# A change to a kernel

A Trainium2 kernel in raw Bass. Each change is traced through the code before it is run; then its result is given, and at the end why.

## The inputs

From the reference program:

~~~python
D_MODEL = 1024
BATCH = 1
SEQ = 128
DEPTH = 2
DEC_BATCH = 1
DEC_SEQ = 512
PAST_LEN = 128
GRID_W = 64
D_SSM = 1024
HEAD_DIM_SSM = 64
N_HEADS_SSM = D_SSM // HEAD_DIM_SSM
N_GROUPS_SSM = 4
D_STATE = 128
D_CONV = 5
SSD_CHUNK = 128
CONV_DIM = D_SSM + 2 * N_GROUPS_SSM * D_STATE
D_GMLP = 1024
N_GROUPS_GMLP = 8
GMLP_GROUP_DIM = D_GMLP // N_GROUPS_GMLP
GMLP_CHUNK = 128
IN_SIZES = (CONV_DIM, D_SSM, 2 * N_HEADS_SSM, D_GMLP, D_GMLP, D_GMLP, D_MODEL, D_MODEL)
D_IN = CONV_DIM + D_SSM + 2 * N_HEADS_SSM + 3 * D_GMLP + 2 * D_MODEL
EPS = 1e-6
kernel_name = 'hybrid_ssd_gmlp_diffusion_step'
_drawn_inputs = setup_inputs
def setup_inputs(seed: int = 0) -> dict:
    key = jax.random.key(seed)
    ks = jax.random.split(key, 24)
    nrm = jax.random.normal
    f32 = jnp.float32
    dt_lo = CONV_DIM + D_SSM
    dt_hi = dt_lo + 2 * N_HEADS_SSM
    w_in = nrm(ks[5], (DEPTH, D_MODEL, D_IN), f32) * D_MODEL ** -0.5
    w_in = w_in.at[:, :, dt_lo:dt_hi].multiply(0.1)
    dt_init = jnp.exp(jax.random.uniform(ks[8], (DEPTH, 2, N_HEADS_SSM), f32,
                                         np.log(1e-3), np.log(1e-1)))
    dt_bias = dt_init + jnp.log(-jnp.expm1(-dt_init))
    return {
        'x_prompt': nrm(ks[0], (BATCH, SEQ, D_MODEL), f32),
        'x_sample': nrm(ks[1], (DEC_BATCH, DEC_SEQ, D_MODEL), f32),
        'state_ssm': 0.5 * nrm(ks[2], (DEC_BATCH, DEPTH, 2, N_HEADS_SSM, HEAD_DIM_SSM, D_STATE), f32),
        'c': nrm(ks[3], (DEC_BATCH, D_MODEL), f32),
        'c_ctx': nrm(ks[4], (D_MODEL,), f32),
        'w_ada': nrm(ks[6], (DEPTH, D_MODEL, 3 * D_MODEL), f32) * 0.5 * D_MODEL ** -0.5,
        'b_ada': 0.01 * nrm(ks[7], (DEPTH, 3 * D_MODEL), f32),
        'norm_w': 1.0 + 0.1 * nrm(ks[9], (DEPTH, D_MODEL), f32),
        'w_in': w_in,
        'conv_w': nrm(ks[10], (DEPTH, D_CONV, CONV_DIM), f32) * D_CONV ** -0.5,
        'conv_b': 0.01 * nrm(ks[11], (DEPTH, CONV_DIM), f32),
        'dt_bias': dt_bias,
        'a_log': jnp.log(jax.random.uniform(ks[12], (DEPTH, 2, N_HEADS_SSM), f32, 1.0, 16.0)),
        'd_skip': 1.0 + 0.1 * nrm(ks[13], (DEPTH, N_HEADS_SSM), f32),
        'ssm_norm_w': 1.0 + 0.1 * nrm(ks[14], (DEPTH, D_SSM), f32),
        'w_out_m': nrm(ks[15], (DEPTH, D_SSM, D_MODEL), f32) * D_SSM ** -0.5,
        'sgu_ln_w': 1.0 + 0.1 * nrm(ks[16], (DEPTH, D_GMLP), f32),
        'sgu_ln_b': 0.1 * nrm(ks[17], (DEPTH, D_GMLP), f32),
        'w_sp': nrm(ks[18], (DEPTH, N_GROUPS_GMLP, GMLP_CHUNK, GMLP_CHUNK), f32) * GMLP_CHUNK ** -0.5,
        'b_sp': 1.0 + 0.1 * nrm(ks[19], (DEPTH, N_GROUPS_GMLP, GMLP_CHUNK), f32),
        'w_out_g': nrm(ks[20], (DEPTH, D_GMLP, D_MODEL), f32) * D_GMLP ** -0.5,
        'w_out': nrm(ks[21], (DEPTH, D_MODEL, D_MODEL), f32) * D_MODEL ** -0.5,
        'final_norm_w': 1.0 + 0.1 * nrm(ks[22], (D_MODEL,), f32),
    }
def setup_inputs(seed=0):
    import zlib
    import numpy as np
    out = dict(_drawn_inputs(seed))
    spreads = {}
    factors = {'conv_b': 2.886,
     'd_skip': 12.576,
     'sgu_ln_w': 5.518,
     'sgu_ln_b': 4.897,
     'b_sp': 5.325,
     'ssm_norm_w': 2.768}
    for name, (base, spread) in spreads.items():
        noise = np.random.default_rng([zlib.crc32(name.encode()), seed]).standard_normal(out[name].shape)
        drawn = base * np.exp(spread * noise) if base else spread * noise
        out[name] = __import__('jax').numpy.asarray(drawn.astype(out[name].dtype))
    for name, factor in factors.items():
        out[name] = (out[name] * factor).astype(out[name].dtype)
    return out
~~~

## The kernel

This version passes the check below. Parts that the changes do not touch are left out, as marked.

~~~python
from contextlib import ExitStack
import concourse.bass as bass
from concourse import mybir
P = 128
DEPTH, DM = 2, 1024
KC = DM // P
CTX, LAT = 128, 512
TOK = CTX + LAT
HALF = TOK // 2
GW, GH = 64, LAT // 64
NCH = TOK // P
NH, HD, NG = 16, 64, 4
HPG = NH // NG
GC = HPG * HD
# ... lines 15 to 42 left out
    for L in range(DEPTH):
# ... lines 44 to 75 left out
ALU = mybir.AluOpType
ACT = mybir.ActivationFunctionType
AXX = mybir.AxisListType.X
# ... lines 79 to 91 stand in the diff
B_AT = [divmod(8 * T_G + 6 * b, 8) for b in range(NU + 2)]
B_AT = [(T_G - 2, 4), (T_G - 1, 8)] + [(p, k + 1) for p, k in B_AT[2:]]
STANDS = sorted([(at, "a", n) for n, at in enumerate(A_AT)]
                + [(PBB_AT, "pbb", 0)]
                + [(at, "sp", n) for n, at in enumerate(SP_AT)] + [(at, "b", n) for n, at in enumerate(B_AT)])
def stands(p):
    return [(at[1], what, n) for at, what, n in STANDS if at[0] == p]
# ... lines 99 to 108 left out
def order_act():
    out = [(8 * (T_UZ + n + 1), "uz", n) for n in range(16)] + [(8 * (T_G + 2 * j + 1), "glg", j) for j in range(8)]
    out += [(8 * p + k + 0.5, what, n) for (p, k), what, n in STANDS if p > T_UZ and what in ("a", "b")]
    out += [(8 * 25 + 4, "store", 7), (8 * 27 + 4, "root", 0)] + [(8 * p + k + 5, "yghi", j) for j, (p, k) in enumerate(SP_AT)]
    return [(what, n) for at, what, n in sorted(out)]
# ... lines 114 to 124 stand in the diff
    return [(what, n) for at, what, n in sorted(out)]
class Chain:
    def __init__(self, eng, sem):
        self.eng, self.sem, self.n = eng, sem, 0
# ... lines 129 to 132 left out
    def wait(self, n=None):
# ... lines 134 to 137 left out
def build(nc, xT, wts, wada, cT, bada, normw, finalw, ssmw, convw, dtb, alog, dskip, lnw, lnb,
# ... lines 139 to 143 left out
    ex_dram = nc.dram_tensor("ex_dram", (DEPTH, NG, 2, HPG, TOK), F32, kind="Internal").ap()
# ... lines 145 to 150 left out
    def place(name, shape, at, dt=F32):
        return nc.alloc_sbuf_tensor_at(name, shape, dt, offset=at)
# ... lines 153 to 157 left out
    ACTB = KC * TOK * 4
# ... lines 159 to 171 left out
    r_uz = region(KC * (TOK + 2) * 4)
    p_lo = place("p_lo", [P, KC, TOK + 2], r_uz, F32R)
    uz = place("uz", [P, KC, TOK], r_uz)
    yg_lo = place("yg_lo", [P, KC, TOK], r_uz, F32R)
    mga = place("mga", [P, KC, TOK], r_uz)
# ... lines 177 to 179 left out
    x_tok = place("x_tok", [P, NCH, DM], r_x)
# ... lines 181 to 185 left out
    r_t = region(ACTB)
    ym_hi = place("ym_hi", [P, KC, TOK], r_t, F32R)
    raw = place("raw", [P, 2, PITCH], r_t)
    cv = place("cv", [P, 2, PITCH], r_t + 8 * PITCH)
    cvt = place("cvt", [P, PITCH], r_t + 16 * PITCH)
    xo = place("xo", [P, 2, PITCH], r_t + 20 * PITCH)
    scp = place("scp", [P, KC, 32], r_t + 20 * PITCH)
    dts = place("dts", [P, KC, 2, 32], r_t + 28 * PITCH)
    dmat = place("dmat", [P, 2, HPG, P], r_t)
    mmat = place("mmat", [P, 2, HPG, P], r_t + 8192)
# ... lines 196 to 202 stand in the diff
    r_wp = region(8 * DM)
    ada_st = place("ada_st", [P, 2, 2, 512], r_wp)
    ada_pre = place("ada_pre", [P, 4 * NF - 1, 2, 512], r_v)
    r_c = region(5 * TOK * 4)
    c_buf = [place(f"c_buf{i}", [P, TOK], r_c + i * TOK * 4) for i in range(5)]
# ... lines 208 to 214 stand in the diff
    ada_row = place("ada_row", [P, 2, 512], r_a1)
    ada_acc = [place(f"ada_acc{i}", [P, 2, 512], at) for i, at in enumerate((r_a0, r_a1))]
    st_at = [r_r + i * 4096 for i in range(5)] + [r_wp, r_wp + 4096, r_a0]
    states = [place(f"states{i}", [P, DM], at) for i, at in enumerate(st_at)]
    tm = place("tm", [P, NCH, 64], r_a1)
    ex = place("ex", [P, 4, NCH, NH], r_a1 + 1280)
    ncf = place("ncf", [P, NCH, NH], r_a1 + 2560)
    ebs = place("ebs", [P, NCH, NH], r_a1 + 2880)
# ... lines 223 to 228 stand in the diff
    tri = new("tri", [P, 2, P])
    maskb = new("maskb", [P, P])
    ident = new("ident", [P, P])
# ... lines 232 to 257 left out
    X = [ctx.enter_context(nc.psum_tensor(f"X{i}", [P, 512], F32)) for i in range(4)]
    def sem(name):
        return ctx.enter_context(nc.semaphore(name))
    w_landed = [sem("w_landed0"), sem("w_landed1")]
    w_split, tile_done, w_go = sem("w_split"), sem("tile_done"), sem("w_go")
    acc_free = [sem("acc_free0"), sem("acc_free1")]
# ... lines 264 to 276 left out
    dtu_ready, dtl_ready = sem("dtu_ready"), sem("dtl_ready")
    ea_ready, diag_ready, ea_mm = sem("ea_ready"), sem("diag_ready"), sem("ea_mm")
    tmT_ready, tm_ready, cum_mm = sem("tmT_ready"), sem("tm_ready"), sem("cum_mm")
    cum_stored, cum_in = sem("cum_stored"), [sem("cum_in0"), sem("cum_in1")]
# ... lines 281 to 287 stand in the diff
    m_ready, y_out = sem("m_ready"), sem("y_out")
    zt_ready = sem("zt_ready")
    pbb_mm, pbb_ready, sp_mm, sp_used = sem("pbb_mm"), sem("pbb_ready"), sem("sp_mm"), sem("sp_used")
    ya_ready, yghi_ready, yg_ready = sem("ya_ready"), sem("yghi_ready"), sem("yg_ready")
# ... lines 292 to 312 left out
    def f(ap):
        return ap.bitcast(F32)
# ... lines 315 to 332 left out
    def _(sp):
# ... lines 334 to 381 left out
        for t in range(2, DEPTH * NT):
# ... lines 383 to 397 left out
            if p == T_ZM + 1:
# ... lines 399 to 401 left out
                for i, k in enumerate((slice(0, KC // 2), slice(KC // 2, KC))):
# ... lines 403 to 411 left out
            for i in range(len(ADA_AT[L])):
                if p == (ADA_AT[L][i - 2] + 3 if i >= 2 else T_ZM + 3):
                    if i == 0:
                        sp.wait_ge(y_out, NU * (L + 1))
# ... lines 416 to 423 left out
    def _(pool):
# ... lines 425 to 446 left out
        def split_lo(slot, q, n):
            pool.wait_ge(s_pool, n)
            nc.gpsimd.tensor_tensor(quarter(w_lo, slot, q), quarter(w_st, slot, q), f(quarter(w_hi, slot, q)),
                                    ALU.subtract).then_inc(w_split, 1)
# ... lines 451 to 467 left out
    def _(pe):
        mm = nc.tensor.matmul
# ... lines 470 to 473 left out
        def v_tile(t, part, ready=None, hooks=()):
# ... lines 475 to 483 left out
            for i in range(VKS):
# ... lines 485 to 489 left out
                for c, out in outs:
# ... lines 491 to 497 left out
                    for n, (w, x) in enumerate(((w_hi, h_hi), (w_lo, h_hi), (w_hi, h_lo))):
                        last = mm(out.rearrange("p (t n) -> p t n", t=VT), x[:, k, P * c:P * (c + 1)],
# ... lines 500 to 507 left out
        def tile(t, hi, lo, ready=None, hooks=(), more=0, ks=KS):
            acc_ready(t)
            for n, k in enumerate(ks):
# ... lines 511 to 518 left out
        def chunk(t, k, hi, lo, ready=None, more=0):
            a, s, cols = acc_of(t), t % 2, slice(k * P, (k + 1) * P)
            split_in(t, k)
            for n, (w, x) in enumerate(((w_hi, hi), (w_lo, hi), (w_hi, lo))):
                if ready is not None and n != 1:
                    pe.wait_ge(ready[n // 2], 8 * ready[2] + k + 1)
                for hf in range(2):
                    n1 = HALF + hf * more
                    last = mm(a[:, hf, 0:n1], w[:, s, cols], x[:, k, hf * HALF:hf * HALF + n1],
                              start=(k == 0 and n == 0), stop=(k == KC - 1 and n == 2))
            return last
        def dt_part(L, half):
# ... lines 531 to 534 left out
            for hf, at, n, v in ((0, 0, CTX, 0), (0, CTX, HALF - CTX, 1), (1, 0, HALF, 1)):
                for j in range(DTG):
                    k = DTG * half + j
                    mm(a[32 * j:32 * j + 32, hf, at:at + n], dts[:, k, v, :], xr[:, k, hf * HALF + at:hf * HALF + at + n],
                       start=(half == 0 and at == 0), stop=(half == 1 and hf == 0 and at > 0))
        def dt_shift(L):
            a = acc_of(("dt", L))
            for k in range(KC):
                j = k % DTG
                last = mm(a[32 * j:32 * j + 32, 1, HALF:HALF + 2], dtw[:, k, :], mods[:, 3 * L, :, k],
# ... lines 545 to 561 left out
        def job_mm(n):
# ... lines 563 to 565 left out
            for b in range(4):
                last = mm(X[2][32 * b:32 * b + 32, 0:8].rearrange("p (v j) -> p v j", v=2), sel[:, :], sums[:, b, :, :],
                          start=True, stop=True)
            last.then_inc(ada_mm, 1)
        def keep_pace(n):
            for _ in range(n):
                mm(acc[0][:, 1, 0:2 * P], ident[:, :], tri[:, :, :].rearrange("p d n -> p (d n)"), start=True, stop=True)
        def first_mm(n, ks=range(KC)):
# ... lines 574 to 579 left out
            for k in ks:
# ... lines 581 to 583 left out
                last = mm(job_rows(n)[32 * j:32 * j + 32, :], scp[:, k, :], ada_first(at + k // 2)[:, k % 2, :],
# ... lines 585 to 587 left out
        def first_tp(n):
# ... lines 589 to 591 left out
            for j in range(4):
                last = mm(X[min(2 + n, 3)][:, 0:8].rearrange("p (v j) -> p j v", v=2)[:, j, :],
                          ada_row[:, n % 2, P * j:P * (j + 1)], sel[:, 0:2], start=True, stop=True)
            last.then_inc(ada_mm, 1)
        def stat_mm(n):
            pe.wait_ge(ssq_ready, n + 1)
            for c in range(NCH):
                last = mm(X[0][:, c:c + 1], ssq[:, P * c:P * (c + 1)], ones[:, 0:1], start=True, stop=True)
            last.then_inc(stat_ready, 1)
        def stat_part(n):
            pe.wait_ge(ssq_ready, n + 1)
            for c in range(NCH):
                last = mm(X[0][:, c:c + 1], ssq[:, P * c:P * (c + 1)], ones[:, 0:1], start=True, stop=True)
            last.then_inc(part_ready, 1)
        def stat_last(n):
            pe.wait_ge(part_out, n // 2)
            pe.wait_ge(sq_ready, 8 * n + KC)
            for c in range(NCH):
                last = mm(X[0][:, 8 + c:9 + c], c_buf[3][:, P * c:P * (c + 1)], ones[:, 0:1], start=True, stop=True)
            last.then_inc(stat_ready, 1)
        def last_tile(t, hi, lo):
            acc_ready(t)
            a, s = acc_of(t), t % 2
            for part, (c0, c1) in enumerate(LAST):
                rows = slice(P * c0, P * c1)
                for at, k in enumerate(KS):
# ... lines 618 to 620 left out
                    for n, (w, x) in enumerate(((w_hi, hi), (w_lo, hi), (w_hi, lo))):
                        last = mm(a[:, part, 0:P * (c1 - c0)], w[:, s, cols], x[:, k, rows],
# ... lines 623 to 632 left out
        def last_sums(part):
            pe.wait_ge(part_out, DEPTH)
            pe.wait_ge(sq_ready, 8 * 2 * DEPTH + KC + part)
            for c in range(*LAST[part]):
                last = mm(X[0][:, 8 + c:9 + c], c_buf[3][:, P * c:P * (c + 1)], ones[:, 0:1], start=True, stop=True)
# ... lines 638 to 650 left out
        def dt_transposes(L):
            pe.wait_ge(dtrow_ready, L + 1)
            for c in range(NCH):
                last = mm(X[2][:, 32 * c:32 * (c + 1)], c_buf[0][:, P * c:P * (c + 1)], sel[:, :],
                          start=True, stop=True)
            if L == 0:
                for v in range(2):
                    last = mm(X[2][:, 32 * (NCH + v):32 * (NCH + v + 1)], bsh[:, RAWT, v:v + 1].broadcast_to([P, P]),
                              sel[:, :], start=True, stop=True)
            last.then_inc(tmT_ready, 1)
            if L == 0:
                pe.wait_ge(diag_ready, 1)
                mm(X[3][:, 0:32 * DEPTH], ones[0:32, :], ea_diag[:, :, :].rearrange("p l h -> p (l h)"),
                   start=True, stop=True).then_inc(ea_mm, 1)
        def dt_cums2(L):
            pe.wait_ge(tm_ready, L + 1)
            pe.wait_ge(v_made, 2 * L + 1)
            mm(X[3][:, 0:80], tri[:, 0, :], tm[:, :, 32:48], start=True, stop=True)
            mm(X[3][:, 80:160], tri[:, 1, :], tm[:, :, 48:64], start=True, stop=True)
            mm(X[3][:, 160:320], ones[:, :], tm[:, :, 32:64], start=True, stop=True)
            for d in range(2):
                for c in range(NCH):
                    last = mm(xcols((X[2], X[3][:, 320:320 + P]), c)[32 * d:32 * d + NH, :],
                              tm[:, c, 32 + NH * d:32 + NH * (d + 1)], tri[:, d, :], start=True, stop=True)
            for c in range(NCH):
                last = mm(xcols((X[2], X[3][:, 320:320 + P]), c)[64:64 + NH, :],
                          tm[:, c, 32 + NH:32 + 2 * NH], maskb[:, :], start=True, stop=True)
            last.then_inc(cum_mm, 1)
        def a_burst(L, a):
# ... lines 680 to 693 stand in the diff
                if a == 0:
                    pe.wait_ge(v_made, 2 * (L + 1))
                nc.tensor.transpose(X[2][:, 0:P], bc[:, g, off:off + P], ident[:, :]).then_inc(bt_mm, 1)
        def b_burst(L, b):
            base = NU * L
            if b >= 4:
                pe.wait_ge(y_out, base + b - 3)
            if b >= 3 and b % 2 == 1:
                pe.wait_ge(m_ready, base + b - 1)
                for s, u in enumerate((b - 3, b - 2)):
                    c, g = B_UNITS[u]
                    for h in range(HPG):
                        i, e = divmod(h, 2)
                        last = mm(X[3][HD * e:HD * (e + 1), GC * s + P * i:GC * s + P * (i + 1)],
                                  x_tok[:, c, g * GC + h * HD:g * GC + (h + 1) * HD], mmat[:, s, h, :],
                                  start=True, stop=True)
            if b >= 2:
                u = b - 2
                c, g = B_UNITS[u]
                if u == HPG:
# ... lines 714 to 716 left out
                if c > 0:
                    cg = bc[:, 4 + g, off:off + P]
                    for d in range(2):
                        for i in range(2):
                            cols = slice(g * GC + P * i, g * GC + P * (i + 1))
                            last = mm(X[u % 2][:, d * GC + P * i:d * GC + P * (i + 1)],
                                      states[2 * (c - 1) + d][:, cols], cg, start=True, stop=True)
                if b >= NU:
                    last.then_inc(fbg_ready, 1)
            if b < NU:
                c, g = B_UNITS[b]
                off = chunk_off(c)
                if b == 0:
                    pe.wait_ge(s_out, NU * (L + 1))
                else:
                    pe.wait_ge(gm_ready, base + b)
                mm(X[2][:, 0:P], bc[:, g, off:off + P], bc[:, 4 + g, off:off + P],
                   start=True, stop=True).then_inc(fbg_ready, 1)
        def pbb_products(L):
            pe.wait_ge(wsp_in, 48 * (L + 1))
            pe.wait_ge(v_made, 2 * (L + 1))
            for i in range(2):
                last = mm(X[i][:, :], ones[:, :], wsp_sb[:, 4 * i:4 * i + 4, :].rearrange("p g n -> p (g n)"),
                          start=True, stop=True)
            last.then_inc(pbb_mm, 1)
        def spatial(L, g):
# ... lines 743 to 747 left out
            for c in range(NCH):
                last = mm(xcols((X[0], X[1]), c), v_tok[:, g, c, :], wsp_sb[:, g, :],
# ... lines 750 to 766 left out
        for L in range(DEPTH):
            T0 = L * NT
            h = (h_hi, h_lo)
            def stand(what, n):
                return lambda: {"a": lambda: a_burst(L, n),
                                "pbb": lambda: pbb_products(L),
                                "sp": lambda: spatial(L, n), "b": lambda: b_burst(L, n)}[what]()
            def within(p):
                return [(k, stand(what, n)) for k, what, n in stands(p)]
# ... lines 776 to 823 left out
    def _(act):
        own = Chain(act, s_act)
        A = nc.scalar.activation
# ... lines 827 to 837 left out
        def root(n):
            if n % 2 == 1 or n == 0:
                act.wait_ge(stat_ready, n + 1)
                A(rst[:, 0, :], X[0][:, 0:NCH], ACT.Sqrt, scale=1.0 / DM, bias=eps_sb[:, 0:1]).then_inc(root_ready, 1)
            else:
                act.wait_ge(sum_ready, n // 2)
                A(rst[:, 0, :], rst[:, 0, :], ACT.Sqrt, scale=1.0 / DM, bias=eps_sb[:, 0:1]).then_inc(root_ready, 1)
        def part_copy(n):
            act.wait_ge(part_ready, n // 2)
            A(rst[:, 0, :], X[0][:, 0:NCH], ACT.Copy).then_inc(part_out, 1)
        def rs_copy(n):
            act.wait_ge(rbc_ready, n + 1)
            A(c_buf[4][:, CTX:TOK], X[0][:, :], ACT.Copy)
            A(c_buf[4][:, 0:CTX], X[1][:, 0:P], ACT.Copy).then_inc(rs_ready, 1)
        def warm_root():
            own.link(A(warm[:, :], eps_sb[:, :], ACT.Sqrt))
        def square(n, k, src):
            if k >= 2:
                act.wait_ge(sq_used, sq_base(n) + k - 1)
            elif n > 0:
                act.wait_ge(stat_ready, n)
            A(c_buf[2 + k % 2][:, :], src, ACT.Square).then_inc(sq_ready, 1)
        def final_weight(k, rows):
            A(xr[:, k, rows], xr[:, k, rows], ACT.Copy, scale=finalw_sb[:, k:k + 1]).then_inc(fw_ready, 1)
        act.wait_ge(c_in, 16)
        A(sc[:, 0, :, :], c_sb[:, :, :], ACT.Tanh, scale=0.5).then_inc(ct_ready, 1)
        def row_copy(n):
# ... lines 865 to 867 left out
            A(ada_row[:, n % 2, :], job_rows(n), ACT.Copy).then_inc(row_out, 1)
# ... lines 869 to 877 left out
        for L in range(DEPTH):
# ... lines 879 to 894 left out
            if L == 0:
# ... lines 896 to 909 left out
                free(("dt", 0), A(halves(c_buf[0]), a[:, :, 0:HALF], ACT.Copy))
                evacuated(act, ("dt", 0))
                act.sem_inc(dtrow_ready, 1)
            else:
# ... lines 914 to 917 left out
                def raw_conv(p):
                    evacuated(act, T0 + p)
                    for n, (dst, src) in enumerate(pieces(halves(raw_buf(p)), *raw_row(p), L)):
# ... lines 921 to 924 left out
                for n, (dst, src) in enumerate(pieces(halves(raw_buf("dt")), *dt_row, L)):
# ... lines 926 to 929 left out
            def a_copies(a):
                if a > 0:
                    c, g = A_UNITS[a - 1]
                    n = NU * L + a
                    act.wait_ge(s_mm, n)
                    cols = slice(g * GC, (g + 1) * GC)
                    if c == 0:
                        if g > 0 or L > 0:
                            act.wait_ge(st_stored, 32 * (NG * L + g))
                        A(ctx_st[:, :], X[3][:, :], ACT.Copy).then_inc(s_out, 1)
                        act.wait_ge(s_out, n)
# ... lines 941 to 943 left out
                    else:
                        if c < NCH - 1:
                            last = A(states[2 * c][:, cols], X[3][:, 0:GC], ACT.Copy)
                        if c > 1:
                            last = A(states[2 * (c - 2) + 1][:, cols], X[3][:, GC:2 * GC], ACT.Copy)
                        last.then_inc(s_out, 1)
                if a < NU:
                    n = NU * L + a
# ... lines 952 to 958 stand in the diff
                act.dma_start(xs_dram[j, 1:NCH, :, :].rearrange("c p n -> p c n"),
                              xo[:, j % 2, LAT0:LAT0 + LAT].rearrange("p (c n) -> p c n", n=P)).then_inc(xs_stored[j % 2], 16)
            def conv_tanh(i):
# ... lines 962 to 966 left out
            def copies(p):
                for k, what, n in stands(p):
                    if what == "a":
                        a_copies(n)
            for p in range(T_UZ):
# ... lines 972 to 1002 left out
                for dst, src in pieces(acc_of(t), *raw_row(i), L):
                    last = A(dst, src, ACT.Copy)
# ... lines 1005 to 1029 left out
            def load_cum(b):
                c, g = B_UNITS[b]
                for d in range(2):
                    h = NH * d + HPG * g
                    act.dma_start(cum_bc[b % 2][:, d, :, :],
                                  cum_dram[L, h:h + HPG, P * c:P * (c + 1)].partition_broadcast(P))\
                        .then_inc(cum_in[b % 2], 16)
            def load_ex(u):
                c, g = B_UNITS[u]
                rows = ex_dram[L, g, :, :, P * c:P * (c + 1)].rearrange("d (i e) t -> e (d i) t", e=2)
                for e in range(2):
                    act.dma_start(ex_bc[u % 2][HD * e:HD * (e + 1), :, :].rearrange("p d (i t) -> p (d i) t", t=P),
                                  rows[e].partition_broadcast(HD)).then_inc(ex_in[u % 2], 16)
            for what, n in order_act():
                if what == "a":
                    a_copies(n)
                elif what == "store":
                    x_store(n)
                elif what == "root":
                    act.wait_ge(vvar, L + 1)
                    A(rv[:, :, :], mv[:, :, 1:2], ACT.Sqrt, bias=eps_sb[:, 0:1]).then_inc(vroot, 1)
                elif what == "yghi":
                    act.wait_ge(ya_ready, 8 * L + n + 1)
                    A(yg_hi[:, n, :], c_buf[4][:, :], ACT.Copy).then_inc(yghi_ready, 1)
# ... lines 1054 to 1059 stand in the diff
                        if n > 1:
                            evacuated(act, t - 2)
                        A(halves(c_buf[0]), acc_of(t)[:, :, 0:HALF], ACT.Tanh, scale=0.5).then_inc(zt_ready, 1)
                    if n == 11:
                        act.wait_ge(xt_done, 8 * (L + 1))
# ... lines 1065 to 1072 stand in the diff
                    act.wait_ge(tile_done, t + 1)
                    evacuated(act, t - 1)
                    free(t, A(halves(c_buf[0]), acc_of(t)[:, :, 0:HALF], ACT.Tanh, scale=0.5))
                else:
                    if 1 <= n <= NU:
                        act.wait_ge(d_ready, NU * L + n)
                        d = dmat[:, (n - 1) % 2, :, :]
                        A(d, d, ACT.Exp).then_inc(e_ready, 1)
                        if n + 1 < NU:
                            load_cum(n + 1)
                    if n < NU:
                        c, g = B_UNITS[n]
                        act.wait_ge(cum_in[n % 2], 32 * (NU // 2 * L + n // 2 + 1))
                        if n >= 2:
                            act.wait_ge(m_ready, NU * L + n - 1)
                        for h in range(HPG):
                            j = HPG * g + h
# ... lines 1090 to 1094 left out
                        act.wait_ge(gm_ready, NU * L + n + 1)
                        if n < 2:
                            act.wait_ge(sp_used, 8 * L + 4 * (n + 1))
                        for h in range(HPG):
                            j = NH + HPG * g + h
                            last = A(gdt[:, n % 2, h, :], gm[:, n % 2, 1, :], ACT.Copy, scale=tm[:, c, j:j + 1])
                        last.then_inc(gb_ready, 1)
                    if HPG <= n - 1 < NU:
                        act.wait_ge(y_out, NU * L + n - 2)
                        load_ex(n - 1)
            for j in range(8):
# ... lines 1106 to 1111 left out
                A(ym_hi[:, j, :], c_buf[1][:, :], ACT.Copy, scale=ssmw_sb[:, L, j:j + 1]).then_inc(ymhi_ready, 1)
            act.dma_start(xr[:, :, :], xT if L == 0 else x_mid).then_inc(x_in, 16)
            def merge_hi(k):
                act.wait_ge(mg_ready, 8 * L + k + 1)
                A(mh_hi[:, k, :], mg[:, k, :], ACT.Copy).then_inc(mhi_ready, 1)
            for j in range(8):
# ... lines 1118 to 1121 left out
                elif j == 1:
# ... lines 1123 to 1129 left out
                if j == 1:
                    act.wait_ge(rbc_ready, 2 * L + 2)
                    A(c_buf[2][:, CTX:TOK], X[0][:, :], ACT.Copy, scale=0.5)
                    A(c_buf[2][:, 0:CTX], X[1][:, 0:P], ACT.Copy, scale=0.5).then_inc(ry_ready, 1)
# ... lines 1134 to 1136 left out
            for j in range(8):
                if L == DEPTH - 1 and j == 7:
                    for part, (c0, c1) in enumerate(LAST):
# ... lines 1140 to 1149 left out
                        A(rst[:, 0, c0:c1], rst[:, 0, c0:c1], ACT.Sqrt, scale=1.0 / DM, bias=eps_sb[:, 0:1])\
# ... lines 1151 to 1162 left out
                if L < DEPTH - 1:
                    act.wait_ge(amul_ready, L + 3)
                    for v, cols in ((0, slice(0, CTX)), (1, slice(CTX, TOK))):
                        last = A(p_hi[:, j, cols], xr[:, j, cols], ACT.Copy, scale=amul[:, L + 1, v, j:j + 1])
                    last.then_inc(phi_ready, 1)
                    if j == 6:
                        act.wait_ge(job_read, 10)
                        A(p_hi[:, :, TOK:TOK + 2], mods[:, 3 * (L + 1), :, :].rearrange("p v k -> p k v"), ACT.Copy)\
# ... lines 1171 to 1174 left out
    def _(dve):
        own = Chain(dve, s_dve)
        TT, STT, TS = nc.vector.tensor_tensor, nc.vector.scalar_tensor_tensor, nc.vector.tensor_scalar
# ... lines 1178 to 1211 left out
        def job_out(n):
# ... lines 1213 to 1216 left out
            TT(mods[:, 3 * L + q, :, cols], total,
# ... lines 1218 to 1225 left out
        def add_square(n, k):
            dve.wait_ge(sq_ready, 8 * n + k + 1)
            src = c_buf[2 + k % 2][:, :]
            ins = nc.vector.tensor_copy(ssq[:, :], src) if k == 0 else TT(ssq[:, :], ssq[:, :], src, ALU.add)
# ... lines 1230 to 1252 left out
        def dt_scaled(L, k0, k1):
            dve.wait_ge(dtw_in, 16 * (L + 1))
            for v in range(2):
                last = TT(dts[:, k0:k1, v, :], dtw[:, k0:k1, :], per_head(amul[:, L, v, k0:k1], 32), ALU.mult)
            last.then_inc(dts_ready, (k1 - k0) // DTG)
        for L in range(DEPTH):
# ... lines 1259 to 1263 left out
            def h_low(k):
                dve.wait_ge(hhi_ready, 8 * L + k + 1)
                for v, cols, r in SEG:
                    last = STT(out=h_lo[:, k, cols], in0=h_pre[:, k, cols], scalar=mods[:, 3 * L, v, k:k + 1],
                               in1=f(h_hi[:, k, cols]), op0=ALU.add, op1=ALU.subtract)
# ... lines 1269 to 1274 left out
            def unscaled(p):
# ... lines 1276 to 1289 left out
                free(t, TT(halves(raw_buf(p)), acc_of(t)[:, :, 0:HALF], halves(c_buf[4]), ALU.mult))
# ... lines 1291 to 1310 left out
            else:
                dve.wait_ge(stat_ready, 2 * L + 1)
                dve.wait_ge(part_out, L)
                TT(rst[:, 0, :], rst[:, 0, :], X[0][:, 8:8 + NCH], ALU.add).then_inc(sum_ready, 1)
# ... lines 1315 to 1331 left out
            def dt_abs():
                dve.wait_ge(tmT_ready, L + 1)
                sums = X[2][:, 0:32 * NCH].rearrange("p (c h) -> p c h", h=32)
                if L == 0:
                    own.link(TT(dtv, sums, per_head(rst[:, 1, :], 32), ALU.mult))
                    TT(dtv[:, 0, :], dtv[:, 0, :], X[2][:, 32 * NCH:32 * (NCH + 1)], ALU.add)
                    own.link(TT(dtv[:, 1:NCH, :], dtv[:, 1:NCH, :], X[2][:, 32 * (NCH + 1):32 * (NCH + 2)]
# ... lines 1339 to 1342 left out
            def dt_plus():
# ... lines 1344 to 1346 left out
                STT(out=e, in0=u, scalar=1.0, in1=e, op0=ALU.subtract, op1=ALU.subtract)
            def dt_finish():
                dve.wait_ge(dtl_ready, L + 1)
                own.link(nc.vector.reciprocal(u, u))
                own.link(TT(e, e, u, ALU.mult))
                own.link(TT(lu, lu, e, ALU.subtract))
# ... lines 1353 to 1356 left out
            def decay_args():
# ... lines 1358 to 1366 left out
                TT(ex[:, 0, :, :], ex[:, 2, :, :], ncf[:, :, :], ALU.add).then_inc(ex_arg, 1)
# ... lines 1368 to 1373 left out
            def state_weights():
                dve.wait_ge(ex_ready, L + 1)
                for d in range(2):
                    last = TT(ex[:, d, :, :], ex[:, d, :, :], tm[:, :, NH * d:NH * (d + 1)], ALU.mult)
                own.link(last)
            def a_unit(a):
                c, g = A_UNITS[a]
# ... lines 1381 to 1391 stand in the diff
                dve.wait_ge(xs_in[j % 2], 64 * (KC // 2 * L + j // 2 + 1))
                nc.vector.transpose(x_tok[:, :, P * j:P * (j + 1)], xs[j % 2][:, :, :, :].rearrange("p c b t -> p (c b t)"))\
                    .then_inc(xt_done, 1)
            for i in range(NCONV):
# ... lines 1396 to 1431 left out
                    dt_finish()
                if i == 5:
                    decay_args()
# ... lines 1435 to 1440 stand in the diff
                i, d = divmod(n, 2)
                if n == 0:
                    dve.wait_ge(st_in, 32 * (L + 1))
                    dve.wait_ge(s_out, NU * (L + 1))
# ... lines 1445 to 1449 left out
                own.link(TT(scan_tmp[:, :].rearrange("p (h w) -> p h w", w=HD),
                            frm[:, :].rearrange("p (h w) -> p h w", w=HD),
                            per_head(ex[:, 2 + d, c, :], HD), ALU.mult))
                ins = TT(to[:, :], to[:, :], scan_tmp[:, :], ALU.add)
# ... lines 1454 to 1474 left out
            def masked(b):
                s = (b - 1) % 2
                dve.wait_ge(e_ready, NU * L + b)
                if b >= 3:
                    dve.wait_ge(fbg_ready, (NU + 2) * L + b + b % 2)
                TT(mmat[:, s, :, :], dmat[:, s, :, :], gdt[:, s, :, :], ALU.mult).then_inc(m_ready, 1)
            def y_unit(u):
# ... lines 1482 to 1484 left out
                if c > 0:
                    if u > 0:
                        dve.wait_ge(y_out, NU * L + u)
                    dve.wait_ge(ex_in[u % 2], 32 * ((NU - NG) // 2 * L + (u - NG) // 2 + 1))
                    own.link(TT(yab[:, :, :], X[u % 2][:, :].rearrange("p (d n) -> p d n", d=2), ex_bc[u % 2][:, :, :],
                                ALU.mult))
                    own.link(TT(yab[:, 0, :], yab[:, 0, :], yab[:, 1, :], ALU.add))
                    TT(yf, yab[:, 0, :], y, ALU.add).then_inc(y_out, 1)
                else:
                    nc.vector.tensor_copy(yf, y).then_inc(y_out, 1)
            def b_unit(b):
                if 1 <= b <= NU:
                    s = (b - 1) % 2
                    c, g = B_UNITS[b - 1]
                    dve.wait_ge(gb_ready, NU * L + b)
                    for h in range(HPG):
                        j = HPG * g + h
# ... lines 1502 to 1506 left out
                dve.wait_ge(fbg_ready, (NU + 2) * L + b + 1)
                if b < NU:
                    s = b % 2
                    if b >= 2:
                        dve.wait_ge(m_ready, NU * L + b - 1)
                    TT(gm[:, s, 0, :], X[2][:, 0:P], tri[:, 0, :], ALU.mult)
                    TT(gm[:, s, 1, :], X[2][:, 0:P], maskb[:, :], ALU.mult).then_inc(gm_ready, 1)
                if b <= NU and b % 2 == 1:
# ... lines 1515 to 1517 left out
                if b == NU + 1:
                    y_unit(NU - 1)
                if b < NU:
                    c, g = B_UNITS[b]
                    s = b % 2
                    dve.wait_ge(t_ready, NU * L + b + 1)
                    last = TT(dmat[:, s, :, :], cum_bc[s][:, 1, :, :], dmat[:, s, :, :], ALU.min)
                    last.then_inc(d_ready, 1)
# ... lines 1526 to 1531 stand in the diff
                    for hf in range(2):
                        ins = nc.vector.bn_stats(bst[:, n, 6 * hf:6 * hf + 6], v_tok[:, 4 * hf:4 * hf + 4, n, :])
                    own.mark(ins)
                elif what == "var":
# ... lines 1536 to 1539 left out
                elif what == "pbb":
# ... lines 1541 to 1546 left out
                elif what == "rv":
                    dve.wait_ge(vroot, L + 1)
                    own.link(nc.vector.reciprocal(rv[:, :, :], rv[:, :, :]))
                elif what == "ln":
                    TS(v_tok[:, :, n, :], v_tok[:, :, n, :], mv[:, n, 0:1], rv[:, n, 0:1], ALU.subtract, ALU.mult)\
                        .then_inc(ln_ready, 1)
                elif what == "scan":
                    scan(n)
                elif what == "turn":
                    x_turn(n)
                elif what == "uz":
# ... lines 1558 to 1563 left out
                    own.mark(TT(uz[:, j, :], uz[:, j, :], c_buf[1][:, :], ALU.mult))
                elif what == "sp":
                    sgu(n)
                elif what == "yglo":
                    dve.wait_ge(yghi_ready, 8 * L + n + 1)
                    TT(yg_lo[:, n, :], c_buf[4][:, :], f(yg_hi[:, n, :]), ALU.subtract).then_inc(yg_ready, 1)
                elif what == "og":
# ... lines 1571 to 1586 left out
            for e in range(2):
                last = nc.vector.tensor_copy(dcol[HD * e:HD * (e + 1), :],
                                             dskip_sb[HD * e:HD * (e + 1), L, :].rearrange("p (k e) -> p e k", e=2)[:, e, :])
            own.link(last)
            dve.wait_ge(y_out, NU * (L + 1))
# ... lines 1592 to 1597 left out
            for j in range(8):
# ... lines 1599 to 1624 left out
                STT(out=ym_lo[:, j, :], in0=c_buf[1][:, :], scalar=ssmw_sb[:, L, j:j + 1], in1=f(ym_hi[:, j, :]),
                    op0=ALU.mult, op1=ALU.subtract).then_inc(ym_ready, 1)
                later(T_ZM + j)
            def merge_lo(k):
                dve.wait_ge(mhi_ready, 8 * L + k + 1)
                TT(mh_lo[:, k, :], mg[:, k, :], f(mh_hi[:, k, :]), ALU.subtract).then_inc(mh_ready, 1)
            rstd(2 * L + 1)
            for j in range(8):
# ... lines 1633 to 1640 left out
                ins = TT(halves(mg[:, j, :]), halves(g), acc_of(t)[:, :, 0:HALF], ALU.mult)
# ... lines 1642 to 1655 left out
            for j in range(8):
# ... lines 1657 to 1674 left out
                if L < DEPTH - 1:
                    dve.wait_ge(phi_ready, 8 * L + j + 1)
                    for v, cols in ((0, slice(0, CTX)), (1, slice(CTX, TOK))):
                        last = STT(out=p_lo[:, j, cols], in0=xr[:, j, cols], scalar=amul[:, L + 1, v, j:j + 1],
                                   in1=f(p_hi[:, j, cols]), op0=ALU.mult, op1=ALU.subtract)
                    last.then_inc(plo_ready, 1)
                    if j == 6:
                        dve.wait_ge(sh_ready, 2 * L + 1)
                        TT(p_lo[:, :, TOK:TOK + 2], mods[:, 3 * (L + 1), :, :].rearrange("p v k -> p k v"),
                           f(p_hi[:, :, TOK:TOK + 2]), ALU.subtract).then_inc(sh_ready, 1)
# ... lines 1685 to 1690 left out
        def last_rstd(part):
            c0, c1 = LAST[part]
            dve.wait_ge(stat_ready, 2 * DEPTH + 1 + part)
            TT(rst[:, 0, c0:c1], rst[:, 0, c0:c1], X[0][:, 8 + c0:8 + c1], ALU.add).then_inc(sum_ready, 1)
            dve.wait_ge(root_ready, 2 * DEPTH + 1 + part)
            nc.vector.reciprocal(rst[:, 1, c0:c1], rst[:, 0, c0:c1]).then_inc(rstd_ready, 1)
        def last_scale(part, n):
# ... lines 1698 to 1700 left out
            TT(xr[:, k0:k1, rows], xr[:, k0:k1, rows],
# ... lines 1702 to 1721 left out
def kernel(**inputs):
# ... lines 1723 to 1728 left out
        L, _, n = w.shape
# ... lines 1730 to 1734 left out
    s = np.cumsum([0, NCONV * P, DM, 32, DM, DM, DM, DM, DM])
    part = [w_in[:, :, s[i]:s[i + 1]] for i in range(8)]
    xbc, zm, dt, u, v, zg, glm, glg = part
    dt = np.concatenate([dt, np.zeros((DEPTH, DM, P - 32), f32)], axis=2)
# ... lines 1739 to 1749 left out
    h0 = a["state_ssm"][0].reshape(DEPTH, 2, DM, P).transpose(0, 1, 3, 2)
    ins = {
        "xT": xT, "wts": wts, "wada": wada,
        "cT": cols(np.stack([a["c_ctx"], a["c"][0]])).transpose(0, 2, 1),
        "bada": cols(a["b_ada"].reshape(DEPTH * 3, DM)), "normw": cols(a["norm_w"]),
# ... lines 1755 to 1757 left out
        "lnb": a["sgu_ln_b"], "wsp": a["w_sp"].transpose(0, 3, 1, 2), "bsp": a["b_sp"].reshape(DEPTH, DM),
# ... lines 1759 to 1764 left out
    st = nc.dram_tensor("st", (DEPTH, 2, P, DM), F32, kind="ExternalOutput").ap()
# ... lines 1766 to 1769 left out
    y = np.asarray(r.results[0]["yT"]).transpose(1, 0, 2).reshape(DM, TOK).T
    new = np.asarray(r.results[0]["st"]).transpose(0, 1, 3, 2).reshape(1, DEPTH, 2, NH, HD, P)
    return (np.ascontiguousarray(y[None, :CTX]), np.ascontiguousarray(y[None, CTX:]), np.ascontiguousarray(new))
~~~

## The check

Each version is built for the chip and then run in the instruction-level simulator with its race detector on. The run must end, and the outputs must be finite and agree with the reference within bounds. A version can fail by a data race, a semaphore race, a deadlock, NaN or inf, wrong values, a read of memory that it has not written, or a refusal by the build. The simulator fills memory that was never written with NaN and refuses most reads of bytes that still belong to an earlier tile.

## Change 1, to the kernel above

~~~diff
--- before.py
+++ after.py
@@ -79,13 +79,13 @@
 A_UNITS = [(c, g) for g in range(NG) for c in range(NCH)]
 B_UNITS = [(c, g) for c in range(NCH) for g in range(NG)]
 NU = len(A_UNITS)
-A_AT = [(20 + a, 2 + 5 * (a == 0)) for a in range(5)] + [(25 + a // 3, 2 + 3 * (a % 3)) for a in range(16)]
+A_AT = [(20, 7), (22, 2), (23, 2), (24, 2)] + [(25 + a // 2, 2 + 4 * (a % 2)) for a in range(14)] + [(32, k) for k in (2, 5, 8)]
 CUMS_AT = V_AT[VT - 1] + 1
 XS_AT = {p + 1: j for j, p in enumerate(CONV_AT[8:])}
 XG_AT = {p + 5: j for j, p in enumerate(CONV_AT[8:])}
 XG_LAST = max(XG_AT)
 READY_AT = {9: (("x", 0),), 10: (("x", 1), ("a", 0), ("a", 1)), 11: (("x", 2),), 12: (("x", 3), ("a", 2)),
-            13: (("a", 3),), 14: (("x", 4), ("a", 4)), 15: (("a", 5), ("x", 5), ("a", 6))}
+            13: (("a", 3),), 14: (("x", 4), ("a", 4)), 15: (("x", 5), ("a", 5))}
 V_BANK = (3, 2)
 PBB_AT = (27, 8)
 SP_AT = [(29, 4), (30, 4), (31, 4), (33, 4), (35, 4), (37, 4), (38, 6), (39, 6)]
@@ -114,11 +114,15 @@
 def order_dve():
     out = [(8 * (T_UZ + n + 1) + 1, "uz", n) for n in range(1, 16, 2)]
     out += [(8 * (T_G + 2 * j + 2) + 1, "og", j) for j in range(8)]
-    out += [(8 * p + k, "a", n) for n, (p, k) in enumerate(A_AT) if 7 <= n < NU]
+    for n, (p, k) in enumerate(A_AT[:NU]):
+        if n >= 4:
+            out += [(8 * p + k + 1.2, "low", n)]
+            if n + 2 < NU:
+                out += [(8 * p + k + 1.3, "a", n + 2)]
     out += [(8 * 25 + 3 + 3 * c, "bn", c) for c in range(NCH)] + [(8 * 26 + 7.5, "var", 0), (8 * 27 + 5, "rv", 0),
                                                                              (8 * 28 + 1.5, "pbb", 0)]
     out += [(8 * 26 + 1, "turn", 6), (8 * 27 + 1, "turn", 7)]
-    out += [(8 * 27 + 6 + 3 * c, "ln", c) for c in range(NCH)] + [(8 * (31 + i) + 1.5, "scan", i) for i in range(6)]
+    out += [(8 * 27 + 6 + 3 * c, "ln", c) for c in range(NCH)] + [(8 * (33 + i) + 1.5, "scan", i) for i in range(6)]
     for j, (p, k) in enumerate(SP_AT):
         out += [(8 * p + k + 4, "sp", j), (8 * p + k + 7, "yglo", j)]
     out += [(8 * p + k, "b", n) for n, (p, k) in enumerate(B_AT)]
@@ -196,7 +200,6 @@
     gdt = place("gdt", [P, 2, HPG, P], r_t + 12288)
     gm = place("gm", [P, 2, 2, P], r_t + 16384)
     yab = place("yab", [P, 2, GC], r_t + 18432)
-    scan_tmp = place("scan_tmp", [P, DM], r_t + 4096)
     wsp_sb = place("wsp_sb", [P, 8, P], r_t + 8192)
     pbb = place("pbb", [P, 8, P], r_t + 12288)
     ctx_st = place("ctx_st", [P, 2 * GC], r_t + 18432)
@@ -208,7 +211,10 @@
     dtw = place("dtw", [P, KC, 32], r_c + TOK * 4)
     xs = [place(f"xs{i}", [P, NCH, 4, 32], r_uz + (6 + i) * TOK * 4) for i in range(2)]
     xw = place("xw", [P, 2, 2, HPG, HD], r_c + 2 * TOK * 4)
-    bt = place("bt", [P, 2, P], r_c + 2 * TOK * 4 + 4096)
+    bt_hi = place("bt_hi", [P, 2, P], r_c + 2 * TOK * 4 + 4096, F32R)
+    xw_hi = place("xw_hi", [P, 2, 2, HPG, HD], r_uz + 10240, F32R)
+    bt_lo = place("bt_lo", [P, 2, P], r_uz + 14336, F32R)
+    scan_tmp = place("scan_tmp", [P, DM], r_c + 2 * TOK * 4)
     dtx = place("dtx", [P, 4, NCH, 32], r_uz)
     cum_bc = [place(f"cum_bc{i}", [P, 2, HPG, P], at) for i, at in enumerate((r_t + 4096, r_c + 2 * TOK * 4))]
     r_a0, r_a1 = region(4096), region(4096)
@@ -223,6 +229,7 @@
     r_cum = region(TOK * 4)
     cum_t = place("cum_t", [80, TOK], r_cum)
     r_ex = region(2 * GC * 4)
+    xw_lo = place("xw_lo", [P, 2, 2, HPG, HD], r_cum, F32R)
     ex_bc = [place(f"ex_bc{i}", [P, 2, GC], at) for i, at in enumerate((r_cum, r_ex))]
     job_part = place("job_part", [P, 2, 16], r_ex)
     ssq = place("ssq", [P, TOK], r_cum)
@@ -281,7 +288,8 @@
     cumT_mm, cum_ready, ex_arg, ex_ready = sem("cumT_mm"), sem("cum_ready"), sem("ex_arg"), sem("ex_ready")
     pads_ready, cv_ready, cvt_ready, conv_done = sem("pads_ready"), sem("cv_ready"), sem("cvt_ready"), sem("conv_done")
     xs_in, xt_done, ln_ready = [sem("xs_in0"), sem("xs_in1")], sem("xt_done"), sem("ln_ready")
-    bt_mm, bt_ready, xw_ready, s_mm, s_out = sem("bt_mm"), sem("bt_ready"), sem("xw_ready"), sem("s_mm"), sem("s_out")
+    bt_mm, xw_ready, s_mm, s_out = sem("bt_mm"), sem("xw_ready"), sem("s_mm"), sem("s_out")
+    up_ready, low_ready = sem("up_ready"), sem("low_ready")
     scan_done, vvar, vroot = sem("scan_done"), sem("vvar"), sem("vroot")
     fbg_ready, t_ready, d_ready, e_ready = sem("fbg_ready"), sem("t_ready"), sem("d_ready"), sem("e_ready")
     gm_ready, gb_ready = sem("gm_ready"), sem("gb_ready")
@@ -680,14 +688,15 @@
             if a > 0:
                 c, g = A_UNITS[a - 1]
                 n = NU * L + a
-                pe.wait_ge(bt_ready, n)
-                pe.wait_ge(xw_ready, n)
+                pe.wait_ge(low_ready, n)
                 if n > 1:
                     pe.wait_ge(s_out, n - 1)
                 s = (a - 1) % 2
                 cols = slice(0, GC) if c == 1 else slice(GC, 2 * GC) if c == NCH - 1 else slice(0, 2 * GC)
-                mm(X[3][:, cols], bt[:, s, :], xw[:, s, :, :, :].rearrange("p d h w -> p (d h w)")[:, cols],
-                   start=True, stop=True).then_inc(s_mm, 1)
+                for i, (b, x) in enumerate(((bt_hi, xw_hi), (bt_lo, xw_hi), (bt_hi, xw_lo))):
+                    last = mm(X[3][:, cols], b[:, s, :], x[:, s, :, :, :].rearrange("p d h w -> p (d h w)")[:, cols],
+                              start=(i == 0), stop=(i == 2))
+                last.then_inc(s_mm, 1)
             if a < NU:
                 c, g = A_UNITS[a]
                 off = chunk_off(c)
@@ -952,7 +961,10 @@
                     act.wait_ge(bt_mm, n + 1)
                     if a >= 2:
                         act.wait_ge(s_mm, n - 1)
-                    A(bt[:, a % 2, :], X[2][:, 0:P], ACT.Copy).then_inc(bt_ready, 1)
+                    A(bt_hi[:, a % 2, :], X[2][:, 0:P], ACT.Copy)
+                    act.wait_ge(xw_ready, n + 1)
+                    A(xw_hi[:, a % 2, :, :, :].rearrange("p d h w -> p (d h w)"),
+                      xw[:, a % 2, :, :, :].rearrange("p d h w -> p (d h w)"), ACT.Copy).then_inc(up_ready, 1)
             def x_store(j):
                 act.wait_ge(conv_done, NCONV * L + 9 + j)
                 act.dma_start(xs_dram[j, 0, :, :], xo[:, j % 2, 0:CTX]).then_inc(xs_stored[j % 2], 16)
@@ -1054,6 +1066,8 @@
                 elif what == "uz":
                     t = T0 + T_UZ + n
                     act.wait_ge(tile_done, t + 1)
+                    if n == 8:
+                        act.wait_ge(s_mm, NU * (L + 1))
                     if n % 2 == 0:
                         free(t, A(halves(uz[:, n // 2, :]), acc_of(t)[:, :, 0:HALF], ACT.Gelu_apprx_tanh))
                     else:
@@ -1065,8 +1079,9 @@
                     if n == 12:
                         act.wait_ge(cum_stored, 32 * (L + 1))
                         act.wait_ge(ex_stored, 32 * (L + 1))
+                        load_cum(0)
+                    if n == 14:
                         act.wait_ge(scan_done, L + 1)
-                        load_cum(0)
                         load_cum(1)
                 elif what == "glg":
                     t = T0 + T_G + 2 * n
@@ -1381,11 +1396,18 @@
                 n = NU * L + a
                 dve.wait_ge(xt_done, 8 * L + 2 * g + 2)
                 if a >= 2:
-                    dve.wait_ge(s_mm, n - 1)
+                    dve.wait_ge(low_ready, n - 1)
                 xg = x_tok[:, c, g * GC:(g + 1) * GC].rearrange("p (h w) -> p h w", w=HD)
                 for d in range(2):
                     last = TT(xw[:, a % 2, d, :, :], xg, per_head(ex[:, d, c, HPG * g:HPG * (g + 1)], HD), ALU.mult)
                 last.then_inc(xw_ready, 1)
+            def a_low(a):
+                n = NU * L + a
+                dve.wait_ge(up_ready, n + 1)
+                s = a % 2
+                flat = [w[:, s, :, :, :].rearrange("p d h w -> p (d h w)") for w in (xw_lo, xw, xw_hi)]
+                TT(flat[0], flat[1], f(flat[2]), ALU.subtract)
+                TT(bt_lo[:, s, :], X[2][:, 0:P], f(bt_hi[:, s, :]), ALU.subtract).then_inc(low_ready, 1)
             def x_turn(j):
                 if L > 0 and j == 0:
                     dve.wait_ge(x_stored, 16)
@@ -1435,6 +1457,8 @@
                     cum_rows()
                 if i == 8:
                     state_weights()
+                if i >= 12:
+                    a_low(i - 12)
                 for what, n in READY_AT.get(i, ()):
                     {"x": x_turn, "a": a_unit}[what](n)
             def scan(n):
@@ -1526,6 +1550,8 @@
             for what, n in order_dve():
                 if what == "a":
                     a_unit(n)
+                elif what == "low":
+                    a_low(n)
                 elif what == "bn":
                     if n == 0:
                         dve.wait_ge(v_made, 2 * (L + 1))
~~~

### Trace

1. Hunks in order.
 - `A_AT`: 4 + 14 + 3 = 21 bursts, ending at (32, 8). `READY_AT[15]` drops unit 6.
 - `order_dve`: adds "low", moves "a" and "scan".
 - `scan_tmp`: r_t+4096 to r_c+5120.
 - `bt` becomes `bt_hi`; `xw_hi` and `bt_lo` sit in r_uz, `xw_lo` at r_cum.
 - Semaphores: `bt_ready` out; `up_ready`, `low_ready` in.
 - PE `a_burst`: three float32r products into X[3].
 - ACT `a_copies`: also writes `xw_hi`.
 - ACT uz: an `s_mm` wait at n == 8; `load_cum(0)` no longer waits for `scan_done`, `load_cum(1)` moves to n == 14.
 - DVE: `a_unit` waits on `low_ready`; new `a_low`, called from the conv loop for i >= 12 and from the ordered list.

2. Counts. NU is 20, and bursts 0 to 20 make 21 entries. `a_low` 0 to 3 run at i = 12 to 15, and 4 to 19 come from the list. `a_unit` 0 to 5 run in the conv loop; 6 to 19 follow low 4 to 17. Each unit gets one of each, so `low_ready` rises by 20 per layer.

3. Slot reuse of `xw`. `a_unit(2)` waits `low_ready` 1 at i = 12, after `a_low(0)` in the same iteration. `a_low(0)` waits `up_ready` 1, which follows ACT's copy out of `xw`. Both readers have finished. Unit 10 waits `low_ready` 9, that is low 8, issued at 8*27+2+1.2 just before it. Unit 19 waits 18, that is low 17. Closed by `dve.wait_ge(low_ready, n - 1)`.

4. Could the split operands be overwritten while PE reads them? ACT's `act.wait_ge(s_mm, n - 1)` stands before both hi copies for a >= 2, so product a-2 is complete. `a_low` sits behind `up_ready`, so `bt_lo` and `xw_lo` inherit that order.

5. Bank X[2]. Transpose a writes it, ACT copies it, DVE reads it after `up_ready`, and the next transpose follows `pe.wait_ge(low_ready, n)`. The Trainium skill's PSUM page makes even two engines reading one bank a collision; here `up_ready` separates them. X[3] keeps the wait `s_out` n-1. The DVE subtract has only one PSUM input, which is legal.

6. Bytes of the r_uz operands. `xw_hi` is 2*2*4*64*4 = 4096 B at 10240 to 14336; `bt_lo` is 1024 B, ending at 15360 = 6*2560, exactly where `xs[0]` begins. `dtx` ends at 2560. They cover rows 4 and 5 of `uz`. Row 4 is first written by ACT uz n = 8, which now waits `s_mm` 20(L+1), after the last product.
 Does that wait block itself? uz 8 stands at 264 and `a_copies(20)` at 264.5. Burst 20 needs `low_ready` 20 and `s_out` 19, both flowing from `a_copies(19)` at 261.5, ahead of uz 8, and low 19 at 262.2. No cycle there. `p_lo` readers are earlier PE work than the transpose whose `bt_mm` ACT awaits.

7. `scan_tmp` at r_c+5120, 4096 B, covers `xw` and `cum_bc[1]`. Scan 0 waits `s_out` 20(L+1), after every `xw` use. `load_cum(1)` waits `scan_done` at n = 14 (order 312), and the last scan stands at 305.5. `cum_bc[0]` no longer shares bytes with `scan_tmp`; ACT waited for `conv_done` 16 in `x_store(7)` before loading it. Consistent.

8. Conv loop progress. DVE at i = 13 now waits ACT's `a_copies(1)` at p = 22, whereas the old waits asked for product 1 at p = 22, needing ACT's p = 21 copies. The placement of `copies(p)` against the tanh steps is in lines left out, so a cycle can be neither shown nor excluded. At i = 12 and i = 15 the requirement on ACT is no later than before.

9. `xw_lo` at r_cum, 4096 B: all 2560 B of r_cum and, if regions are adjacent, 1536 B of r_ex. Tenants of r_cum: `cum_t`, `ex_bc0`, `ssq`. `ex_bc` loads come after `y_out`, hence after the products. `ssq` is used in the root phases, away from these units. `cum_t` remains: it is filled around `cum_rows()`, before i = 8, and its name and semaphores (`cum_ready`, `cum_stored`) point to DMAs that send it to `cum_dram`.

10. What orders those DMA reads before the first `xw_lo` write? `a_low(0)` at i = 12 has only `dve.wait_ge(up_ready, n + 1)`. Behind `up_ready` lie `bt_mm`, `xw_ready` and `s_mm`; behind them PE waits `v_made`, `s_out`, `low_ready`, and `a_unit` waits `xt_done`. None counts a store of `cum_t`. The printed waits for `cum_stored` and `ex_stored` are ACT's at uz n == 12, order 296, far after i = 12 and after low 19. Formerly nothing printed wrote r_cum between `cum_rows` and that point, so no earlier wait was needed.

11. Could elapsed time or another DMA stand in? `xs_in` counts other DMAs, and the Trainium skill's DMA page says completion is not FIFO per issuing engine and that only the full semaphore count shows a transfer finished. So no printed line shows that the `x_turn` waits cover the `cum_t` stores. The stores are issued several tiles earlier and probably finish in time, so values might be right, but no printed line orders the accesses. The issuing lines and a possible earlier wait on `cum_stored` in the conv loops are left out; no printed line supplies one.

12. Forecast. The split arithmetic, slots, banks and `uz` bytes are well ordered. The gap is DVE's write of `xw_lo` over `cum_t` while its store DMAs are not yet awaited, present in both layers. A data race is the likeliest first failure, ahead of the possible conv-loop cycle.

Verdict before the run: it fails with a data race (chance of passing: 36 in 100).

### Result

The version passed the check. It also gave the right result on a Trainium2 chip.

## Why change 1 passed

A near version failed with a data race:

~~~text
RaceCondition: Single-core race (core 0)
WRITE(uz_61) without proper synchronization with prior op READ(xw_hi_97) which is DVE instruction #322, but this WRITE is only synchronized with DVE instructions through #321.
Prior Instruction I-14551 : DVE TensorTensor wait:S[up_ready]>=20 out=[dt.float32r@xw_lo_119_set+512:[[1024, 128], [1, 512]]] in=[dt.float32@xw_95_set+512:[[1024, 128], [1, 512]], dt.float32@xw_hi_97_set+512:[[1024, 128], [1, 512]]] op=AluOpType.subtract 
[cut]
~~~

From that version to this one:

~~~diff
--- before.py
+++ after.py
@@ -1067,4 +1067,6 @@
                     t = T0 + T_UZ + n
                     act.wait_ge(tile_done, t + 1)
+                    if n == 8:
+                        act.wait_ge(s_mm, NU * (L + 1))
                     if n % 2 == 0:
                         free(t, A(halves(uz[:, n // 2, :]), acc_of(t)[:, :, 0:HALF], ACT.Gelu_apprx_tanh))
~~~

The tightest place is `uz` over the new split operands. `xw_hi` takes bytes 10240 to 14336 of r_uz; `uz` rows are 2560 B, so row 4, written by ACT at uz n = 8, covers 10240 to 12800. Slot 1 of `xw_hi` starts at 12288.

The near version's message names this pair. Its reader waits `S[up_ready]>=20` at offset +512: that is `a_low(19)` of layer 0, slot 1. The writer is `uz`, ordered only through DVE #321, one short of #322. So `act.wait_ge(tile_done, t + 1)` did not cover it.

The one differing hunk adds `act.wait_ge(s_mm, NU * (L + 1))` at n == 8. `s_mm` 20 rises after the products of burst 20, which PE starts behind `pe.wait_ge(low_ready, n)` with n = 20; `low_ready` 20 is on the last DVE instruction of `a_low(19)`, behind the subtract named. The wait therefore also covers PE's reads of `xw_hi` and `bt_lo`.

It does not block itself: it needs `s_out` 19 from `a_copies(19)` at 261.5, ahead of uz 8 at 264.

The deciding rule is the Trainium skill's architecture page: engines run in parallel and only semaphores order them. The message agrees, and the chip run was right.

The trace in hindsight. Step 6 found the riskiest place and closed it with the right line. The forecast went wrong in steps 9 to 12, over `xw_lo` on r_cum.

Those steps assumed that DMAs read `cum_t` and that nothing before i = 12 awaits them. Neither the DMAs nor the body of `cum_rows()` is printed; the DMAs were inferred from the names `cum_stored` and `cum_dram`. The printed lines hold no read of `cum_t` at all, so they show no unordered pair. Step 11 noted this, yet step 12 stated the gap as present in both layers. ACT's later wait on `cum_stored` at n == 12 guards loading from DRAM and does not show that it is the first wait. The pass refutes the race; which line, if any, orders the pair is not printed.

Step 8's possible cycle at i = 13 was left open, and the pass shows that none occurred. The other recounted numbers stand: 21 bursts, 20 lows per layer, `bt_lo` ending at 15360.

To carry over. When new operands are placed over a buffer that another engine fills later, find the first overlapping write and the semaphore that follows the last read on every reading engine. Do not forecast a race on a pair when one of its two accesses has only been inferred from names.
